# A change to a kernel

A Trainium2 kernel in Tile. Each change is traced through the code before it is run; then its result is given, and at the end why.

## The inputs

From the reference program:

~~~python
D_MODEL = 2048
BATCH = 1
SEQ = 256
DEPTH = 1
MIX_WIDTH = D_MODEL
ATTN_WIDTH = D_MODEL // 2
HEAD_DIM = 128
N_HEADS = ATTN_WIDTH // HEAD_DIM
DILATION_PATTERNS = ((128, 1), (512, 4), (2048, 16))
SSM_WIDTH = MIX_WIDTH - ATTN_WIDTH
SSM_GROUP = 16
N_SSM_GROUPS = SSM_WIDTH // SSM_GROUP
STATE_DIM = 64
SSM_CHUNK = 128
IN_WIDTH = 3 * ATTN_WIDTH + SSM_WIDTH
D_FF = 4 * D_MODEL
N_MOD = 6
EPS = 1e-6
DT_MIN = 1e-3
DT_MAX = 1e-1
kernel_name = "hymba_dilated_attn_s5_sqrelu_adaln"
_drawn_inputs = setup_inputs
def setup_inputs(seed: int = 0) -> dict:
    key = jax.random.key(seed)
    ks = jax.random.split(key, 26)
    f32 = jnp.float32
    nrm = lambda k, shape, scale: jax.random.normal(k, shape, f32) * scale
    G, P = N_SSM_GROUPS, STATE_DIM
    lam_im_base = jnp.pi * jnp.arange(P, dtype=f32)
    return {
        "x": nrm(ks[0], (BATCH, SEQ, D_MODEL), 1.0),
        "c": nrm(ks[1], (BATCH, D_MODEL), 1.0),
        "w_ada": nrm(ks[2], (DEPTH, D_MODEL, N_MOD * D_MODEL), 0.5 * D_MODEL ** -0.5),
        "b_ada": nrm(ks[3], (DEPTH, N_MOD * D_MODEL), 0.01),
        "norm1_g": 1.0 + nrm(ks[4], (DEPTH, D_MODEL), 0.01),
        "w_in": nrm(ks[5], (DEPTH, D_MODEL, IN_WIDTH), D_MODEL ** -0.5),
        "q_norm_g": 1.0 + nrm(ks[6], (DEPTH, HEAD_DIM), 0.01),
        "k_norm_g": 1.0 + nrm(ks[7], (DEPTH, HEAD_DIM), 0.01),
        "lam_re": -0.5 + nrm(ks[8], (DEPTH, G, P), 0.01),
        "lam_im": lam_im_base + nrm(ks[9], (DEPTH, G, P), 0.01),
        "log_step": jax.random.uniform(ks[10], (DEPTH, G), f32, math.log(DT_MIN), math.log(DT_MAX)),
        "b_re": nrm(ks[11], (DEPTH, G, P, SSM_GROUP), (2.0 * SSM_GROUP) ** -0.5),
        "b_im": nrm(ks[12], (DEPTH, G, P, SSM_GROUP), (2.0 * SSM_GROUP) ** -0.5),
        "c_re": nrm(ks[13], (DEPTH, G, SSM_GROUP, P), (2.0 * P) ** -0.5),
        "c_im": nrm(ks[14], (DEPTH, G, SSM_GROUP, P), (2.0 * P) ** -0.5),
        "d_skip": nrm(ks[15], (DEPTH, SSM_WIDTH), 1.0),
        "w_glu": nrm(ks[16], (DEPTH, SSM_WIDTH, SSM_WIDTH), SSM_WIDTH ** -0.5),
        "b_glu": nrm(ks[17], (DEPTH, SSM_WIDTH), 0.01),
        "attn_out_g": 1.0 + nrm(ks[18], (DEPTH, ATTN_WIDTH), 0.01),
        "ssm_out_g": 1.0 + nrm(ks[19], (DEPTH, SSM_WIDTH), 0.01),
        "w_out": nrm(ks[20], (DEPTH, MIX_WIDTH, D_MODEL), MIX_WIDTH ** -0.5),
        "norm2_g": 1.0 + nrm(ks[21], (DEPTH, D_MODEL), 0.01),
        "w_ff1": nrm(ks[22], (DEPTH, D_MODEL, D_FF), D_MODEL ** -0.5),
        "w_ff2": nrm(ks[23], (DEPTH, D_FF, D_MODEL), D_FF ** -0.5),
    }
def setup_inputs(seed=0):
    import zlib
    import numpy as np
    out = dict(_drawn_inputs(seed))
    spreads = {}
    factors = {'b_ada': 3.083,
     'norm1_g': 8.0,
     'q_norm_g': 8.0,
     'k_norm_g': 8.0,
     'lam_re': 64.0,
     'lam_im': 32.736,
     'log_step': 37.864,
     'b_re': 46.384,
     'b_im': 48.6,
     'c_re': 43.232,
     'c_im': 49.12,
     'b_glu': 49.342,
     'attn_out_g': 60.601,
     'ssm_out_g': 58.832,
     'norm2_g': 36.619}
    for name, (base, spread) in spreads.items():
        noise = np.random.default_rng([zlib.crc32(name.encode()), seed]).standard_normal(out[name].shape)
        drawn = base * np.exp(spread * noise) if base else spread * noise
        out[name] = __import__('jax').numpy.asarray(drawn.astype(out[name].dtype))
    for name, factor in factors.items():
        out[name] = (out[name] * factor).astype(out[name].dtype)
    return out
~~~

## The kernel

This version passes the check below. Parts that the changes do not touch are left out, as marked.

~~~python
import math
import numpy as np
import concourse.bacc as bacc
import concourse.bass as bass
import concourse.tile as tile
from concourse import bass_utils, mybir
F32 = mybir.dt.float32
F32R = mybir.dt.float32r
I32 = mybir.dt.int32
AF = mybir.ActivationFunctionType
ALU = mybir.AluOpType
PSUM = bass.MemoryType.PSUM
P = 128
SEQ = 256
DM = 2048
AW = 1024
HD = 128
NH = 8
DFF = 8192
EPS = 1e-6
RQ = 4
NB = 512
RAW = 5
RINGS = (('Q', 'K'), ('raw',), ('T0', 'PD', 'raw', 'raw'), ('T0', 'raw', 'raw'), ('raw',), ('HA', 'U', 'WB0'), ('HA', 'PD'))
PUMPS = (2.0, 2.0, 1.0, 1.0, 1.0, 1.0, 1.0, 0.5, 0.5, 2.5, 1.0, 2.0, 1.0, 0.5)
COLS = {}
_o = 0
for _n, _w in (
    ("b_ada", 96), ("n1g", 16), ("n2g", 16), ("aog", 8), ("sog", 8), ("bglu", 8), ("qg", 1), ("kg", 1),
    ("c", 16), ("d", 8), ("lam_re", 32), ("lam_im", 32), ("log_step", 32),
):
    COLS[_n] = slice(_o, _o + _w)
    _o += _w
NCOLS = _o
SUB = [0, 2, 1, 3]
PE_BLOCKS = (0, 1, 4, 5, 10, 11, 12, 16)
ADA_ORDER = (4, 0, 5, 1, 6, 2, 7, 3, 8, 9, 10, 11, 12, 16, 13, 17, 14, 18, 15, 19, 20, 21, 22, 23)
def _patterns():
# ... lines 39 to 41 left out
    for off, qt, keys in ((0, tok[0], tok[0]), (128, tok[1], tok.reshape(-1))):
        d = qt[:, None] - keys[None, :]
        n = np.zeros(d.shape, np.int64)
        for window, dil in ((128, 1), (512, 4), (2048, 16)):
# ... lines 46 to 49 left out
    eye = np.eye(P, dtype=np.float32)
    return np.concatenate([eye, eye[:, 0:32] + eye[:, 32:64] + eye[:, 64:96] + eye[:, 96:], dist, lnc], axis=1)
def _layout(a):
    f = lambda n: np.asarray(a[n], np.float32)
    cols = lambda v: np.ascontiguousarray(v.reshape(-1, P).T)
    x = f("x")[0].reshape(2, 32, 4, DM)[:, :, SUB].transpose(0, 2, 1, 3).reshape(SEQ, DM)
    chan = np.arange(AW).reshape(4, 8, 2, 16).transpose(0, 2, 1, 3).reshape(AW)
    state = lambda v: v.reshape(32, 2, 64).transpose(1, 2, 0).reshape(P, 32)
    small = np.concatenate(
        [
            cols(f("b_ada")[0]), cols(f("norm1_g")[0]), cols(f("norm2_g")[0]), cols(f("attn_out_g")[0]),
            cols(f("ssm_out_g")[0][chan]), cols(f("b_glu")[0][chan]), cols(f("q_norm_g")[0]), cols(f("k_norm_g")[0]),
            cols(f("c")[0]),
            f("d_skip")[0].reshape(8, 4, 32).transpose(1, 2, 0).reshape(P, 8),
            state(f("lam_re")[0]), state(f("lam_im")[0]),
            state(np.repeat(f("log_step")[0][:, None], 64, axis=1)),
        ],
        axis=1,
    )
    def wt(w):
        k, n = w.shape
        return w.reshape(k // 512, 4, P, n // 512, 512).transpose(0, 3, 2, 1, 4)
    def wp(w):
        k, n = w.shape
        return w.reshape(k // 512, 4, P, n // 256, 2, P).transpose(3, 0, 2, 4, 1, 5).reshape(n // 256, k // 512, P, 2, 512)
    w_ada = f("w_ada")[0]
    blocks = []
    for b in range(24):
        wb = w_ada[:, 512 * b : 512 * b + 512]
        if b in PE_BLOCKS:
            blocks.append(wb.reshape(4, 4, P, 512).transpose(0, 2, 1, 3).reshape(4, P, DM))
        else:
            blocks.append(wb.T.reshape(4, P, DM))
    w_in = f("w_in")[0]
    w_in = np.concatenate([w_in[:, 3 * AW :], w_in[:, : 3 * AW]], axis=1)
    bb = np.stack([f("b_re")[0], f("b_im")[0]]).reshape(2, 32, 2, 64, 16).transpose(2, 3, 0, 1, 4)
    cc = np.stack([f("c_re")[0], f("c_im")[0]]).reshape(2, 32, 2, 16, 64).transpose(2, 4, 0, 1, 3)
    out = {
        "small": small,
        "consts": _patterns(),
        "cbc": np.broadcast_to(f("c")[0], (P, DM)),
        "xT": x.T.reshape(16, P, SEQ).transpose(1, 0, 2),
        "w_ada": np.stack(blocks),
        "w_in": wt(w_in),
        "w_glu": wt(f("w_glu")[0][chan][:, chan]),
        "w_out": wp(np.concatenate([f("w_out")[0][:AW], f("w_out")[0][AW:][chan]])),
        "w_ff1": wp(f("w_ff1")[0]),
        "w_ff2": wp(f("w_ff2")[0]),
        "bb": bb.reshape(P, 2, 2, 16, 16).transpose(0, 2, 1, 3, 4),
        "cc": cc.reshape(P, 2, 32, 16),
    }
    return {k: np.ascontiguousarray(v) for k, v in out.items()}
class _K:
    def __init__(self, nc, tc, I, out, pools):
        self.nc, self.tc, self.I, self.out = nc, tc, I, out
        self.sb, self.ps = pools
        self.n = 0
    def t(self, tag, shape, dt=F32, bufs=1):
        self.n += 1
        return self.sb.tile(list(shape), dt, name=f"{tag}_{self.n}", tag=tag, bufs=bufs)
    def acc(self):
        self.n += 1
        return self.ps.tile([P, NB], F32, name=f"acc_{self.n}", tag="acc", bufs=4)
    def tr(self):
        self.n += 1
        return self.ps.tile([P, NB], F32, name=f"tr_{self.n}", tag="tr", bufs=4)
    def tt(self, out, a, b, op, eng=None):
        return (eng or self.nc.vector).tensor_tensor(out, a, b, op=op)
    def mul(self, out, a, b, eng=None):
        return self.tt(out, a, b, ALU.mult, eng)
    def add(self, out, a, b, eng=None):
        return self.tt(out, a, b, ALU.add, eng)
    def sub(self, out, a, b, eng=None):
        return self.tt(out, a, b, ALU.subtract, eng)
    def ts(self, out, a, s1, op0, s2=None, op1=None, eng=None):
        e = eng or self.nc.vector
        if op1 is None:
            e.tensor_scalar(out, a, s1, None, op0=op0)
        else:
            e.tensor_scalar(out, a, s1, s2, op0=op0, op1=op1)
    def stt(self, out, a, s, b, op0, op1, accum=None):
        if accum is None:
            self.nc.vector.scalar_tensor_tensor(out, a, s, b, op0=op0, op1=op1)
        else:
            self.nc.vector.scalar_tensor_tensor(out, a, s, b, op0=op0, op1=op1, accum_out=accum)
    def copy(self, out, a, scale=1.0):
        self.last_act = self.nc.scalar.activation(out, a, AF.Copy, scale=scale).ins
    def rsqrt(self, out, v, tmp, tmp2):
        nc = self.nc
        nc.scalar.activation(tmp, v, AF.Sqrt)
        nc.vector.reciprocal(out, tmp)
        self.mul(tmp, out, out)
        self.mul(tmp2, tmp, v)
        self.ts(tmp2, tmp2, -0.5, ALU.mult, 1.5, ALU.add)
        return self.mul(out, out, tmp2)
    def split(self, hi, lo, v):
        self.copy(hi, v)
        return self.sub(lo, v, hi.bitcast(F32))
    def raw(self, src, tag="raw"):
        raw = self.t(tag, [P, 2, NB], bufs=RAW if tag == "raw" else 1)
        self.nc.sync.dma_start(raw, src)
        return raw
    def load_w(self, src):
        parts = []
        for j in range(2):
            raw = self.raw(src[:, 2 * j : 2 * j + 2])
            hi = self.t("wh", [P, 2, NB], F32R, bufs=3)
            lo = self.t("wl", [P, 2, NB], F32R, bufs=3)
            self.split(hi, lo, raw)
            parts.append((hi, lo))
        return lambda kk: (parts[kk // 2][0][:, kk % 2, :], parts[kk // 2][1][:, kk % 2, :])
    def mm3(self, ps, xh, xl, wh, wl, start, stop):
        mm = self.nc.tensor.matmul
        mm(ps, xh, wh, start=start, stop=False)
        mm(ps, xh, wl, start=False, stop=False)
        mm(ps, xl, wh, start=False, stop=stop)
def _body(nc, tc, I, out, sb, ps):
    k = _K(nc, tc, I, out, (sb, ps))
    t, tr = k.t, k.tr
    mul, add, sub, ts, stt, copy = k.mul, k.add, k.sub, k.ts, k.stt, k.copy
    mm = nc.tensor.matmul
    small = t("small", [P, NCOLS])
    nc.sync.dma_start(small, I["small"])
    col = {n: small[:, s] for n, s in COLS.items()}
    xTf = t("XT", [P, 16, SEQ])
    for j in range(4):
# ... lines 176 to 178 left out
    ident, ident4 = idents[:, 0:P], idents[:, P:]
    c0 = t("T0", [P, 2, 32, 16])
    cbc = t("cbc", [P, DM])
    ones = t("ones", [P, 1])
    nc.vector.memset(ones, 1.0)
    sigc = t("sigc", [P, 16])
    nc.scalar.activation(sigc, col["c"], AF.Sigmoid)
    cpad = t("cpad", [P, 16, 32])
    nc.vector.memset(cpad, 0.0)
    mul(cpad[:, :, 0:1].rearrange("p a b -> p (a b)"), sigc, col["c"])
    mod = t("mod", [P, 96])
    first = [t(tag, [P, 4, NB]) for tag in ("Q", "K", "U", "V")]
    for tag in ("TO", "CA"):
        w = t(tag, [P, 8, NB])
        first += [w[:, 0:4], w[:, 4:8]]
    ring = {"tags": ("raw",), "i": 0, "first": 0}
    def ada_raw(src):
        if ring["first"] < 8:
            raw = first[ring["first"]]
            ring["first"] += 1
            nc.sync.dma_start(raw, src.rearrange("p (a n) -> p a n", a=4))
            return [raw]
        ring["i"] += 1
        tag = ring["tags"][ring["i"] % len(ring["tags"])]
        if tag not in ("raw", "T0"):
            raw = t(tag, [P, 4, NB])
            nc.sync.dma_start(raw, src.rearrange("p (a n) -> p a n", a=4))
            return [raw]
        return [k.raw(src[:, 2 * NB * i : 2 * NB * i + 2 * NB].rearrange("p (a n) -> p a n", a=2), tag) for i in range(2)]
    def ada_pieces(b):
        c4 = slice(4 * b, 4 * b + 4)
        if b in PE_BLOCKS:
            acc = tr()
            for g in range(4):
                q = 0
                for raw in ada_raw(I["w_ada"][b, g]):
                    for i in range(raw.shape[1]):
                        k.last_ada = mm(
                            acc[32 * q : 32 * q + 32, :], cpad[:, 4 * g + q, :], raw[:, i, :],
                            start=g == 0, stop=g == 3,
                        ).ins
                        q += 1
                if g < 3:
                    yield
            rows = t("rows", [P, NB], bufs=2)
            copy(rows, acc)
            pc = tr()
            for j in range(4):
                mm(pc[:, j : j + 1], rows[:, 128 * j : 128 * j + 128], ones, start=True, stop=True)
            add(mod[:, c4], pc[:, 0:4], col["b_ada"][:, c4])
        else:
            part = t("adap", [P, 2, 4], bufs=2)
            for j in range(4):
                o = 0
                for i, raw in enumerate(ada_raw(I["w_ada"][b, j])):
                    n = raw.shape[1] * NB
                    rf = raw.rearrange("p a n -> p (a n)")
                    stt(rf, rf, 1.0, cbc[:, o : o + n], ALU.mult, ALU.mult, accum=part[:, i, j : j + 1])
                    o += n
                if i:
                    add(part[:, 0, j : j + 1], part[:, 0, j : j + 1], part[:, 1, j : j + 1])
                if j < 3:
                    yield
            add(mod[:, c4], part[:, 0], col["b_ada"][:, c4])
        yield
    state = {"left": 96, "gen": None, "due": 0.0}
    def pump(n=1, until=None):
        while n > 0 and state["left"] > (96 - until if until is not None else 0):
            if state["left"] % 4 == 0:
                state["gen"] = ada_pieces(ADA_ORDER[24 - state["left"] // 4])
            next(state["gen"])
            state["left"] -= 1
            n -= 1
    pump(3)
    rw = t("HB", [P, 4, SEQ])
    onek, sel = rw[:, 3, 0:32], rw[:, 3, P : 2 * P]
    nc.vector.memset(onek, 1.0 / DM)
    nc.vector.memset(sel, 1.0 / 32.0)
    pss, psb = tr(), tr()
    for j in range(16):
        sq = t("rows", [P, NB], bufs=2)[:, 0:SEQ]
        nc.scalar.activation(sq, xTf[:, j], AF.Square)
        q = 32 * (j % 4)
        with tc.issue_after(k.last_ada):
            mm(pss[q : q + 32, 0:SEQ], onek, sq, start=j < 4, stop=j >= 12)
    copy(rw[:, 1], pss[:, 0:SEQ])
    with tc.issue_after(k.last_ada):
        mm(psb[:, 0:SEQ], sel, rw[:, 1], start=True, stop=True)
    rbc = t("rbc", [P, SEQ])
    ts(rw[:, 0], psb[:, 0:SEQ], EPS, ALU.add)
    rbc_end = k.rsqrt(rbc, rw[:, 0], rw[:, 1], rw[:, 2]).ins
    g1c = t("g1c", [P, 16])
    hs = {}
    def make_h(kg):
        hs[kg] = t("HA" if kg % 2 == 0 else "HB", [P, 2, 4, SEQ], F32R)
        c4 = slice(4 * kg, 4 * kg + 4)
        stt(g1c[:, c4], mod[:, 16 + 4 * kg : 20 + 4 * kg], 1.0, col["n1g"][:, c4], ALU.add, ALU.mult)
        for kc in range(4 * kg, 4 * kg + 4):
            v = xTf[:, kc]
            mul(v, v, rbc)
            nc.scalar.activation(v, v, AF.Identity, bias=mod[:, kc : kc + 1], scale=g1c[:, kc : kc + 1])
            end = k.split(hs[kg][:, 0, kc % 4], hs[kg][:, 1, kc % 4], v)
        return end.ins
    accs = {}
    def w_in_part(pp, kg, n, first, last):
        w = k.load_w(I["w_in"][kg, n])
        for kk in range(4):
            wh, wl = w(kk)
            for m in range(2):
                tok = slice(P * m, P * m + P)
                k.mm3(
                    pp[m], hs[kg][:, 0, kk, tok], hs[kg][:, 1, kk, tok], wh, wl, first and kk == 0, last and kk == 3
                )
    def w_in_evict(pp, n):
        c = "uqkv"[n // 2]
        fresh = (c, n % 2) not in accs
        accs[c, n % 2] = True
        if c not in accs:
            accs[c] = t(c.upper(), [P, 2, AW])
        for m in range(2):
            d = accs[c][:, m, NB * (n % 2) : NB * (n % 2) + NB]
            if fresh:
                copy(d, pp[m])
            else:
                add(d, pp[m], d)
    def w_in_block(n, kgs):
        pp = [k.acc(), k.acc()]
        for kg in kgs:
            w_in_part(pp, kg, n, kg == kgs[0], kg == kgs[-1])
            yield
        w_in_evict(pp, n)
    def w_in_pair(n, kgs):
        pp = [[k.acc(), k.acc()] for _ in range(2)]
        for kg in kgs:
            for i in range(2):
                w_in_part(pp[i], kg, n + i, kg == kgs[0], kg == kgs[-1])
                if kg == kgs[-1]:
                    w_in_evict(pp[i], n + i)
                yield
    sm = t("sm", [P, 5, 32])
    LOG2E, LN2H, LN2L, MAG = 1.4426950408889634, 0.693145751953125, 1.428606765330187e-06, 12582912.0
    apow = t("apow", [P, 4, 2, 2, 32])
    s5 = {}
    def s5_small():
        tmp = t("HA", [P, 14, 32])
        T = [tmp[:, i] for i in range(7)]
        I0 = t("smi", [P, 32], I32)
        def exp_parts(z, pm, p2):
            zc, n, r = T[0], T[1], T[2]
            ts(zc, z, -87.33, ALU.max, 88.0, ALU.min)
            ts(n, zc, LOG2E, ALU.mult, MAG, ALU.add)
            ts(n, n, -MAG, ALU.add)
# ... lines 331 to 388 left out
    def s5_powers():
        px, py = s5["ar"], s5["ai"]
        tmp = t("s5t", [P, 4, 32])
        T = [tmp[:, i] for i in range(4)]
# ... lines 393 to 402 left out
    def cmul(dr, di, sv, xr, xi, X, Y, conj):
        bc2 = lambda v: v[:, None, :, None].to_broadcast([P, 2, v.shape[1], 16])
        mul(X, sv, bc2(xr))
        mul(Y, sv, bc2(xi))
        if conj:
            add(dr, X[:, 0], Y[:, 1])
            sub(di, X[:, 1], Y[:, 0])
        else:
            sub(dr, X[:, 0], Y[:, 1])
            add(di, X[:, 1], Y[:, 0])
    def pad_write(dst, src):
        for gp in range(2):
            pr = slice(64 * gp, 64 * gp + 64)
            copy(dst(gp)[pr], src[pr])
# ... lines 417 to 421 left out
    def b_step(d, w, X, Y):
        rr = slice(16 * w, 16 * w + 16)
        xr, xi = (s5["ar"], s5["ai"]) if d else (s5["fr"], s5["fi"])
        cmul(bpow[w][:, d, 0], bpow[w][:, d, 1], bpow[w][:, (d + 3) % 4], xr[:, rr], xi[:, rr], X, Y, False)
# ... lines 426 to 439 left out
    def ca_step(d, X, Y, rr=slice(0, 32)):
        if d == 0:
            ts(c0[:, 1], c0[:, 1], -1.0, ALU.mult)
        cv = ca[:, rr, :, d - 1, :].rearrange("p r i j -> p i r j") if d else c0[:, :, rr]
        nv = ca[:, rr, :, d, :].rearrange("p r i j -> p i r j")
        cmul(nv[:, 0], nv[:, 1], cv, s5["ar"][:, rr], s5["ai"][:, rr], X, Y, True)
# ... lines 446 to 474 left out
    def state_in():
        H = t("XT", [P, 2, 32, 64])
        nc.gpsimd.memset(H[:, :, :, 0:1].rearrange("p i r c -> p i (r c)"), 0.0)
        for r2 in range(0, 32, 4):
            pt = tr()
            pv = pt.rearrange("p (r i c) -> p r i c", r=4, i=2)
            for r in range(r2, r2 + 4):
                for ri in range(2):
                    mm(pv[:, r - r2, ri], wb[r // 8][:, r % 8, ri], u2[:, :, r, :], start=True, stop=True)
            copy(H[:, :, r2 : r2 + 4, 1:64].rearrange("p i r c -> p r i c"), pv[:, :, :, 0:63])
        return H
# ... lines 486 to 498 left out
    def scan():
        for lvl in range(3):
            st = 2 << lvl
            scan_step(lvl, st - 1, 64 // st, st)
        for c in range(15, 64, 8):
            scan_step(3, c, 1, 1)
        for lvl in (2, 1, 0):
            st = 2 << lvl
            scan_step(lvl, st + st // 2 - 1, 64 // st - 1, st)
    def pump_at(i, until=96):
        state["due"] += PUMPS[i]
        n = int(state["due"] + 1e-6)
        state["due"] -= n
        pump(n, until)
    def run(gen, i):
        for _ in gen:
            pump_at(i)
# ... lines 516 to 577 left out
    for n in (0, 1):
        run(w_in_block(n, [3]), 6)
    ring["tags"] = RINGS[4]
    u2 = t("PD", [P, 2, 32, 32])
    for ch in range(2):
        nc.vector.transpose(u2[:, ch].rearrange("p r c -> p (r c)"), accs["u"][:, ch])
    H = state_in()
    scan()
# ... lines 586 to 592 left out
    for i in range(8):
        j, m, h = i // 4, i // 2 % 2, i % 2
        sqs = t("rows", [P, NB], bufs=2)
        nc.scalar.activation(sqs, qk[j][:, m, NB * h : NB * h + NB], AF.Square)
        nc.vector.reduce_sum(
            qss[:, 0, 4 * i : 4 * i + 4], sqs.rearrange("p (h e) -> p h e", h=4), axis=mybir.AxisListType.X
        )
    ts(qss[:, 0], qss[:, 0], 1.0 / HD, ALU.mult, EPS, ALU.add)
    k.rsqrt(qss[:, 1], qss[:, 0], qss[:, 2], qss[:, 3])
    for j in range(2):
        for m in range(2):
            v = qk[j][:, m].rearrange("p (h e) -> p h e", h=NH)
            mul(v, v, qss[:, 1, 16 * j + 8 * m : 16 * j + 8 * m + 8, None].to_broadcast([P, NH, HD]))
    qg = t("qg", [P, 1])
    ts(qg, col["qg"], -(HD ** -0.5), ALU.mult)
    slopes = [2.0 ** (-(h + 1)) for h in range(NH)]
    ring["tags"] = RINGS[5]
    yv = t("WB1", [P, 2, 32, 32])
    qkT = t("WB2", [P, 2, 2, 2, SEQ])
# ... lines 612 to 615 left out
    nc.sync.dma_start(bw[:, 2:4].rearrange("p a n -> p (a n)"), I["consts"][:, P + 32 :])
    def y_block(r8):
        pt = k.acc()
        pv = pt.rearrange("p (r c) -> p r c", r=8)
        for r in range(r8, r8 + 8):
            mm(pv[:, r - r8], toep[:, r].rearrange("p g s j -> p (g s j)"), u2[:, :, r, :], start=True, stop=False)
            for ri in range(2):
                for gp in range(2):
                    pr = slice(64 * gp, 64 * gp + 64)
                    mm(
                        pv[pr, r - r8], ca[pr, r, ri].rearrange("p s j -> p (s j)"), H[pr, ri, r, :],
                        start=False, stop=ri == 1,
                    )
        copy(yv[:, :, r8 : r8 + 8], pt.rearrange("p (r h c) -> p h r c", r=8, h=2))
    def att_scores(hp):
        for j in range(2):
            pt = tr()
            for e in range(2):
                for m in range(2):
                    h = 2 * hp + e
                    nc.tensor.transpose(
                        pt[:, 256 * e + P * m : 256 * e + P * m + P], qk[j][:, m, HD * h : HD * h + HD], ident
                    )
            nc.scalar.activation(
                qkT[:, hp % 2, j].rearrange("p e n -> p (e n)"), pt, AF.Copy, scale=qg if j == 0 else col["kg"]
            )
        for e in range(2):
            h = 2 * hp + e
            bias = bw[:, e]
            stt(bias, dist, slopes[h], lnc, ALU.mult, ALU.add)
            qT, kT = qkT[:, hp % 2, 0, e], qkT[:, hp % 2, 1, e]
            pq = tr()
            mm(pq[:, 0:128], qT[:, 0:128], kT[:, 0:128], start=True, stop=True)
            mm(pq[:, 128:384], qT[:, 128:256], kT, start=True, stop=True)
            sc = pw[:, 2 * (hp % 2) + e]
            den = t("den", [P, 6], bufs=4)
            for i, sl in enumerate((slice(0, 128), slice(128, 384))):
                nc.vector.tensor_tensor_reduce(
                    sc[:, sl], pq[:, sl], bias[:, sl], 1.0, 3e38, op0=ALU.add, op1=ALU.min, accum_out=den[:, i : i + 1]
                )
                nc.scalar.activation(
                    sc[:, sl], sc[:, sl], AF.Exp, bias=den[:, i : i + 1], scale=-1.0, accum_out=den[:, 2 + i : 3 + i]
                )
            nc.vector.reciprocal(den[:, 4:6], den[:, 2:4])
            for i, sl in enumerate((slice(0, 128), slice(128, 384))):
                ts(sc[:, sl], sc[:, sl], den[:, 4 + i : 5 + i], ALU.mult)
    def att_values(hp):
        po = k.acc()
        for e in range(2):
            h = 2 * hp + e
            sc = pw[:, 2 * (hp % 2) + e]
            pp = tr()
            for i in range(3):
                nc.tensor.transpose(pp[:, P * i : P * i + P], sc[:, P * i : P * i + P], ident)
            pT = pts[e]
            copy(pT, pp[:, 0:384])
            vh = lambda m: va[:, m, HD * h : HD * h + HD]
            o = 256 * e
            mm(po[:, o : o + 256], vh(0), pT[:, 0:256], start=True, stop=False)
            mm(po[:, o + 128 : o + 256], vh(1), pT[:, 256:384], start=False, stop=True)
        nc.scalar.activation(asq[:, min(hp, 1)], po, AF.Square)
        if hp:
# ... lines 678 to 680 left out
    def branch_rstd(sqv, o):
        pn = tr()
        nh = sqv.shape[1]
        for m in range(2):
            for h in range(nh):
                mm(pn[:, m : m + 1], sqv[:, h, P * m : P * m + P], ones, start=h == 0, stop=h == nh - 1)
        ts(rs[:, 1, o : o + 2], pn[:, 0:2], 1.0 / AW, ALU.mult, EPS, ALU.add)
        k.rsqrt(rs[:, 0, o : o + 2], rs[:, 1, o : o + 2], rs[:, 2, o : o + 2], rs[:, 3, o : o + 2])
# ... lines 689 to 701 left out
    for rb in range(4):
# ... lines 703 to 712 left out
        )
        k.split(yg_h[:, sl].rearrange("p g n -> p (g n)"), yg_l[:, sl].rearrange("p g n -> p (g n)"), g)
    sq2 = t("WB0", [P, 8, SEQ])
    for n in range(2):
        pz = [p[:, 0:SEQ] for p in (k.acc(), k.acc(), k.acc(), k.acc())]
        for kg in range(2):
            w = k.load_w(I["w_glu"][kg, n])
            pump_at(10)
            for kk in range(4):
                c = 4 * kg + kk
                wh, wl = w(kk)
                for e in range(4):
                    o, sl = pz[e], slice(P * e, P * e + P)
                    mm(o, wh[:, sl], yg_h[:, c], start=c == 0, stop=False)
                    mm(o, wh[:, sl], yg_l[:, c], start=False, stop=False)
                    mm(o, wl[:, sl], yg_h[:, c], start=False, stop=c == 7)
        for e in range(4):
            o = pz[e]
            oc = 4 * n + e
            sg = t("rows", [P, NB], bufs=2)[:, 0:SEQ]
            nc.scalar.activation(sg, o, AF.Sigmoid, bias=col["bglu"][:, oc : oc + 1])
            mul(yg[:, oc], sg, yg[:, oc])
            nc.scalar.activation(sq2[:, oc], yg[:, oc], AF.Square)
        att_scores(1 + n)
        if n == 0:
            ring["tags"] = RINGS[6]
            att = t("U", [P, NH, SEQ])
        att_values(n)
    def row_bcast(dst, cols):
        pg = tr()
        for m in range(2):
            mm(pg[:, P * m : P * m + P], cols[:, m : m + 1].to_broadcast([P, P]), ident, start=True, stop=True)
        nc.vector.tensor_copy(dst, pg[:, 0:SEQ])
    def branch_scale(tags, v, g, sqv, o):
        branch_rstd(sqv, o)
        rb = t("rbc", [P, SEQ])
        row_bcast(rb, rs[:, 0, o : o + 2])
        b = [t(tag, [P, 8 // len(tags), 2, SEQ], F32R) for tag in tags]
        b = [w[:, c] for w in b for c in range(8 // len(tags))]
        for c in range(8):
            stt(v[:, c], v[:, c], g[:, c : c + 1], rb, ALU.mult, ALU.mult)
            k.split(b[c][:, 0], b[c][:, 1], v[:, c])
        return b
    xss = branch_scale(("CA",), yg, col["sog"], sq2, 2)
    pump(99, until=48)
    z = t("XT", [P, 16, SEQ])
    for j in range(4):
        nc.sync.dma_start(z[:, 4 * j : 4 * j + 4], I["xT"][:, 4 * j : 4 * j + 4])
    def load_p(src):
        w = k.raw(src)
        hi = t("wh", [P, 2, 4, P], F32R, bufs=3)
        lo = t("wl", [P, 2, 4, P], F32R, bufs=3)
        flat = lambda v: v.rearrange("p e k n -> p e (k n)")
        k.split(flat(hi), flat(lo), w)
        return hi, lo
    def pair_part(pp, src, xs, first, last):
        hi, lo = load_p(src)
        for e in range(2):
            for kk in range(4):
                mm(pp[e], hi[:, e, kk], xs[kk].rearrange("p s n -> p (s n)"), start=first and kk == 0, stop=False)
            for kk in range(4):
                mm(pp[e][:, 0:SEQ], lo[:, e, kk], xs[kk][:, 0], start=False, stop=last and kk == 3)
    def pair_bank(bank, src, xs, first, last):
        hi, lo = load_p(src)
        for e in range(2):
            o = bank[:, SEQ * e : SEQ * e + SEQ]
            for kk in range(4):
                mm(o, hi[:, e, kk], xs[kk][:, 0], start=first and e + kk == 0, stop=False)
                mm(o, hi[:, e, kk], xs[kk][:, 1], start=False, stop=False)
            for kk in range(4):
                mm(o, lo[:, e, kk], xs[kk][:, 0], start=False, stop=last and e + kk == 4)
    def w_out_pair(half, x8, np_):
        bank = k.acc()
        for kg in range(2):
            xs = x8[4 * kg : 4 * kg + 4]
            pair_bank(bank, I["w_out"][np_, 2 * half + kg], xs, kg == 0, kg == 1)
        for e in range(2):
            c = 2 * np_ + e
            stt(z[:, c], bank[:, SEQ * e : SEQ * e + SEQ], mod[:, 32 + c : 33 + c], z[:, c], ALU.mult, ALU.add)
    for np_ in range(8):
        w_out_pair(1, xss, np_)
# ... lines 794 to 796 left out
        if np_ == 1:
            att_values(3)
            xat = branch_scale(("Q", "K"), att, col["aog"], asq[:, 0].rearrange("p (e n) -> p e n", e=2), 0)
        if np_ % 2:
            pump_at(11)
    pn2 = tr()
    nsq = [t("V", [P, 8, SEQ]), t("WB0", [P, 8, SEQ])]
    for np_ in range(8):
        w_out_pair(0, xat, np_)
        if np_ % 2:
            pump_at(12, 64)
        sq = nsq[np_ // 4][:, 2 * (np_ % 4) : 2 * (np_ % 4) + 2]
        nc.scalar.activation(sq, z[:, 2 * np_ : 2 * np_ + 2], AF.Square)
        for e in range(2):
            for m in range(2):
                mm(
                    pn2[:, m : m + 1], sq[:, e, P * m : P * m + P], ones,
                    start=np_ + e + m == 0, stop=np_ + e + m == 9,
                )
    n2 = t("n2", [P, 4, 2])
    ts(n2[:, 1], pn2[:, 0:2], 1.0 / DM, ALU.mult, EPS, ALU.add)
    k.rsqrt(n2[:, 0], n2[:, 1], n2[:, 2], n2[:, 3])
    r2 = t("rbc", [P, SEQ])
    row_bcast(r2, n2[:, 0])
    h2 = [t("TO", [P, 8, 2, SEQ], F32R), t("CA", [P, 8, 2, SEQ], F32R)]
    h2 = [h2[c // 8][:, c % 8] for c in range(16)]
    g2c = t("g2c", [P, 16])
    def make_h2(kg):
        pump(99, until=56 + 8 * kg)
        c4 = slice(4 * kg, 4 * kg + 4)
        stt(g2c[:, c4], mod[:, 64 + 4 * kg : 68 + 4 * kg], 1.0, col["n2g"][:, c4], ALU.add, ALU.mult)
        for c in range(4 * kg, 4 * kg + 4):
            if c % 2 == 0:
                vv = t("rows", [P, 2, SEQ], bufs=2)
            v = vv[:, c % 2]
            stt(v, z[:, c], g2c[:, c : c + 1], r2, ALU.mult, ALU.mult)
            sh = mod[:, 48 + c : 49 + c]
            nc.scalar.activation(h2[c][:, 0], v, AF.Identity, bias=sh)
            stt(h2[c][:, 1], v, sh, h2[c][:, 0].bitcast(F32), ALU.add, ALU.subtract)
    pump(99, until=64)
    ring["tags"] = ("raw",)
    slots = [t(s, [P, 4, 2, SEQ], F32R) for s in ("HA", "U", "WB1", "HB", "V", "WB0", "Q", "K")]
    def ff1_slot(np_):
        return slots[np_ // 2 % 8][:, 2 * (np_ % 2) : 2 * (np_ % 2) + 2]
    pa = [t("WB2", [P, 4, NB]), t("WB3", [P, 4, NB]), t("PD", [P, 4, NB]), t("T0", [P, 2, NB])]
    part = [pa[i // 4][:, i % 4] for i in range(14)] + [t("cpad", [P, NB]), t("apow", [P, NB])]
    def ff1_half(base):
        banks = [tr() for _ in range(4)] + [k.acc() for _ in range(4)]
        for kg in range(2):
            if base == 0:
                make_h2(kg)
            for i in range(8):
                pair_bank(banks[i], I["w_ff1"][base + i, kg], h2[4 * kg : 4 * kg + 4], kg == 0, kg == 1)
                pump_at(13, 80)
        for i in range(8):
            copy(part[base + i], banks[i])
    def ff1(np_):
        pp = [k.acc(), k.acc()]
        if np_ % 2 == 0:
            pump(1)
        kgs = range(2, 4) if np_ < 16 else range(4)
        for kg in kgs:
            pair_part(pp, I["w_ff1"][np_, kg], h2[4 * kg : 4 * kg + 4], kg == kgs[0], kg == 3)
        aa = ff1_slot(np_)
        v = t("rows", [P, 2, SEQ], bufs=2)
        for e in range(2):
            if np_ < 16:
                add(v[:, e], pp[e][:, SEQ : 2 * SEQ], part[np_][:, SEQ * e : SEQ * e + SEQ])
            else:
                copy(v[:, e], pp[e][:, SEQ : 2 * SEQ])
            add(v[:, e], pp[e][:, 0:SEQ], v[:, e])
        stt(v, v, 0.0, v, ALU.max, ALU.mult)
        copy(aa[:, :, 0], v)
        sub(aa[:, :, 1], v, aa[:, :, 0].bitcast(F32))
    def ff2(G, np_):
        pp = [k.acc(), k.acc()]
        for kg in range(4):
            a = slots[(4 * G + kg) % 8]
            pair_part(pp, I["w_ff2"][np_, 4 * G + kg], [a[:, kk] for kk in range(4)], kg == 0, kg == 3)
        for e in range(2):
            c = 2 * np_ + e
            y = y2[c]
            for s in (1, 0):
                p = pp[e][:, SEQ * s : SEQ * s + SEQ]
                if G == 3:
                    stt(y, p, mod[:, 80 + c : 81 + c], y, ALU.mult, ALU.add)
                elif G == 0 and s == 1:
                    copy(y, p)
                else:
                    add(y, p, y)
            if G == 3:
                nc.sync.dma_start(out[c], y)
    ff1_half(0)
    ff1_half(8)
    make_h2(2)
    make_h2(3)
    for np_ in range(8):
        ff1(np_)
    y2 = [t("WB2", [P, 8, SEQ]), t("WB3", [P, 8, SEQ])]
    y2 = [y2[c // 8][:, c % 8] for c in range(16)]
    for G in range(4):
        if G < 3:
            for np_ in range(2):
                ff1(8 * G + 8 + np_)
        if G == 3:
            pump(99)
            for c in range(16):
                stt(y2[c], y2[c], mod[:, 80 + c : 81 + c], z[:, c], ALU.mult, ALU.add)
        for np_ in range(8):
            ff2(G, np_)
        if G < 3:
            for np_ in range(2, 8):
                ff1(8 * G + 8 + np_)
def _build(arrays):
    nc = bacc.Bacc("TRN2", target_bir_lowering=False, num_devices=1)
    I = {
        n: nc.dram_tensor(n, a.shape, mybir.dt.from_np(a.dtype), kind="ExternalInput").ap() for n, a in arrays.items()
    }
    out = nc.dram_tensor("out_0_dram", (16, P, SEQ), F32, kind="ExternalOutput").ap()
    with tile.TileContext(nc, schedule_with_timeline_sim=True) as tc:
        with tc.tile_pool(name="sb", bufs=1) as sb, tc.tile_pool(name="ps", bufs=1, space=PSUM) as ps:
            _body(nc, tc, I, out, sb, ps)
    return nc
def kernel(**inputs):
    arrays = _layout(inputs)
    nc = _build(arrays)
    r = bass_utils.run_bass_kernel_spmd(nc, [arrays], core_ids=[0])
    got = r.results[0]["out_0_dram"]
    got = got.reshape(DM, SEQ).T.reshape(2, 4, 32, DM)[:, SUB].transpose(0, 2, 1, 3).reshape(1, SEQ, DM)
    return np.ascontiguousarray(got)
~~~

## The check

Each version is built for the chip and then run in the instruction-level simulator with its race detector on. The run must end, and the outputs must be finite and agree with the reference within bounds. A version can fail by a data race, a semaphore race, a deadlock, NaN or inf, wrong values, a read of memory that it has not written, or a refusal by the build. The simulator fills memory that was never written with NaN and refuses most reads of bytes that still belong to an earlier tile. Tile gives a tile its slot at its first write; tiles of one tag take their slots in the order in which the code first writes them, while other ready work may be reordered; a deadlock over slots is found when the kernel is built. The race detector takes semaphore waits and drains, with what follows from them, as order. Queue order serves between TensorE's matmuls and transposes, except in the row-tile case below; on another engine it does not order a compute instruction's write after an earlier compute instruction's read, whatever the distance. It also counts as data races, when nothing orders them, two engines on one PSUM bank and 32-partition quadrant, reads included; two matmuls from different row tiles of one tiling mode into one bank and quadrant; and two Pool instructions in which different Q7 cores both read or both write the same 16 partitions, the cores being counted from each operand's start partition. A wait on an engine's compute instruction covers its earlier compute instructions. Most reads of SBUF or PSUM bytes last written under another tensor's name are refused, padding included.

## Change 1, to the kernel above

~~~diff
--- before.py
+++ after.py
@@ -1,3 +1,4 @@
+import contextlib
 import math
 import numpy as np
 import concourse.bacc as bacc
@@ -21,8 +22,9 @@
 RQ = 4
 NB = 512
 RAW = 5
-RINGS = (('Q', 'K'), ('raw',), ('T0', 'PD', 'raw', 'raw'), ('T0', 'raw', 'raw'), ('raw',), ('HA', 'U', 'WB0'), ('HA', 'PD'))
-PUMPS = (2.0, 2.0, 1.0, 1.0, 1.0, 1.0, 1.0, 0.5, 0.5, 2.5, 1.0, 2.0, 1.0, 0.5)
+PLACES = ("Q", "K", "U", "V", "TO", "CA", "PD", "HA", "WB0")
+RINGS = (('Q', 'K'), ('raw',), ('PD', 'raw', 'raw'), ('raw',), ('raw',), ('HA', 'U', 'WB0'), ('HA', 'PD'))
+PUMPS = (2.0, 2.0, 1.0, 1.0, 1.0, 1.0, 1.0, 0.5, 0.5, 2.5, 1.0, 2.0, 1.0, 0.4)
 COLS = {}
 _o = 0
 for _n, _w in (
@@ -103,8 +105,11 @@
     def __init__(self, nc, tc, I, out, pools):
         self.nc, self.tc, self.I, self.out = nc, tc, I, out
         self.sb, self.ps = pools
+        self.drain = None
         self.n = 0
     def t(self, tag, shape, dt=F32, bufs=1):
+        if self.drain and tag in PLACES:
+            self.drain()
         self.n += 1
         return self.sb.tile(list(shape), dt, name=f"{tag}_{self.n}", tag=tag, bufs=bufs)
     def acc(self):
@@ -144,7 +149,9 @@
         return self.mul(out, out, tmp2)
     def split(self, hi, lo, v):
         self.copy(hi, v)
-        return self.sub(lo, v, hi.bitcast(F32))
+        r = self.sub(lo, v, hi.bitcast(F32))
+        self.last_split = r.ins
+        return r
     def raw(self, src, tag="raw"):
         raw = self.t(tag, [P, 2, NB], bufs=RAW if tag == "raw" else 1)
         self.nc.sync.dma_start(raw, src)
@@ -162,7 +169,7 @@
         mm = self.nc.tensor.matmul
         mm(ps, xh, wh, start=start, stop=False)
         mm(ps, xh, wl, start=False, stop=False)
-        mm(ps, xl, wh, start=False, stop=stop)
+        self.last_main = mm(ps, xl, wh, start=False, stop=stop).ins
 def _body(nc, tc, I, out, sb, ps):
     k = _K(nc, tc, I, out, (sb, ps))
     t, tr = k.t, k.tr
@@ -205,51 +212,68 @@
             nc.sync.dma_start(raw, src.rearrange("p (a n) -> p a n", a=4))
             return [raw]
         return [k.raw(src[:, 2 * NB * i : 2 * NB * i + 2 * NB].rearrange("p (a n) -> p a n", a=2), tag) for i in range(2)]
-    def ada_pieces(b):
+    def behind(name):
+        ins = getattr(k, name, None)
+        return tc.issue_after(ins) if ins is not None else contextlib.nullcontext()
+    accs_ada = {}
+    def ada_piece(b, g):
         c4 = slice(4 * b, 4 * b + 4)
+        raws = ada_raw(I["w_ada"][b, g])
+        yield
         if b in PE_BLOCKS:
-            acc = tr()
-            for g in range(4):
-                q = 0
-                for raw in ada_raw(I["w_ada"][b, g]):
+            if g == 0:
+                accs_ada[b] = tr()
+            acc = accs_ada[b]
+            q = 0
+            with behind("last_main"):
+                for raw in raws:
                     for i in range(raw.shape[1]):
                         k.last_ada = mm(
                             acc[32 * q : 32 * q + 32, :], cpad[:, 4 * g + q, :], raw[:, i, :],
                             start=g == 0, stop=g == 3,
                         ).ins
                         q += 1
-                if g < 3:
-                    yield
-            rows = t("rows", [P, NB], bufs=2)
-            copy(rows, acc)
-            pc = tr()
-            for j in range(4):
-                mm(pc[:, j : j + 1], rows[:, 128 * j : 128 * j + 128], ones, start=True, stop=True)
-            add(mod[:, c4], pc[:, 0:4], col["b_ada"][:, c4])
+            if g == 3:
+                rows = t("rows", [P, NB], bufs=2)
+                copy(rows, acc)
+                pc = tr()
+                for j in range(4):
+                    mm(pc[:, j : j + 1], rows[:, 128 * j : 128 * j + 128], ones, start=True, stop=True)
+                add(mod[:, c4], pc[:, 0:4], col["b_ada"][:, c4])
         else:
-            part = t("adap", [P, 2, 4], bufs=2)
-            for j in range(4):
-                o = 0
-                for i, raw in enumerate(ada_raw(I["w_ada"][b, j])):
+            if g == 0:
+                accs_ada[b] = t("adap", [P, 2, 4], bufs=2)
+            part = accs_ada[b]
+            o = 0
+            with behind("last_split"):
+                for i, raw in enumerate(raws):
                     n = raw.shape[1] * NB
                     rf = raw.rearrange("p a n -> p (a n)")
-                    stt(rf, rf, 1.0, cbc[:, o : o + n], ALU.mult, ALU.mult, accum=part[:, i, j : j + 1])
+                    stt(rf, rf, 1.0, cbc[:, o : o + n], ALU.mult, ALU.mult, accum=part[:, i, g : g + 1])
                     o += n
                 if i:
-                    add(part[:, 0, j : j + 1], part[:, 0, j : j + 1], part[:, 1, j : j + 1])
-                if j < 3:
-                    yield
-            add(mod[:, c4], part[:, 0], col["b_ada"][:, c4])
+                    add(part[:, 0, g : g + 1], part[:, 0, g : g + 1], part[:, 1, g : g + 1])
+                if g == 3:
+                    add(mod[:, c4], part[:, 0], col["b_ada"][:, c4])
         yield
-    state = {"left": 96, "gen": None, "due": 0.0}
+    state = {"left": 96, "due": 0.0}
+    pending = []
+    def drain():
+        while pending:
+            next(pending.pop(0))
     def pump(n=1, until=None):
+        drain()
         while n > 0 and state["left"] > (96 - until if until is not None else 0):
-            if state["left"] % 4 == 0:
-                state["gen"] = ada_pieces(ADA_ORDER[24 - state["left"] // 4])
-            next(state["gen"])
+            drain()
+            i = 96 - state["left"]
+            piece = ada_piece(ADA_ORDER[i // 4], i % 4)
+            next(piece)
+            pending.append(piece)
             state["left"] -= 1
             n -= 1
+    k.drain = drain
     pump(3)
+    drain()
     rw = t("HB", [P, 4, SEQ])
     onek, sel = rw[:, 3, 0:32], rw[:, 3, P : 2 * P]
     nc.vector.memset(onek, 1.0 / DM)
@@ -270,14 +294,19 @@
     g1c = t("g1c", [P, 16])
     hs = {}
     def make_h(kg):
+        drain()
         hs[kg] = t("HA" if kg % 2 == 0 else "HB", [P, 2, 4, SEQ], F32R)
         c4 = slice(4 * kg, 4 * kg + 4)
         stt(g1c[:, c4], mod[:, 16 + 4 * kg : 20 + 4 * kg], 1.0, col["n1g"][:, c4], ALU.add, ALU.mult)
         for kc in range(4 * kg, 4 * kg + 4):
             v = xTf[:, kc]
-            mul(v, v, rbc)
-            nc.scalar.activation(v, v, AF.Identity, bias=mod[:, kc : kc + 1], scale=g1c[:, kc : kc + 1])
-            end = k.split(hs[kg][:, 0, kc % 4], hs[kg][:, 1, kc % 4], v)
+            sh = mod[:, kc : kc + 1]
+            stt(v, v, g1c[:, kc : kc + 1], rbc, ALU.mult, ALU.mult)
+            hi = hs[kg][:, 0, kc % 4]
+            k.last_act = nc.scalar.activation(hi, v, AF.Identity, bias=sh).ins
+            end = nc.vector.scalar_tensor_tensor(
+                hs[kg][:, 1, kc % 4], v, sh, hi.bitcast(F32), op0=ALU.add, op1=ALU.subtract
+            )
         return end.ins
     accs = {}
     def w_in_part(pp, kg, n, first, last):
@@ -622,10 +651,10 @@
             for ri in range(2):
                 for gp in range(2):
                     pr = slice(64 * gp, 64 * gp + 64)
-                    mm(
+                    k.last_main = mm(
                         pv[pr, r - r8], ca[pr, r, ri].rearrange("p s j -> p (s j)"), H[pr, ri, r, :],
                         start=False, stop=ri == 1,
-                    )
+                    ).ins
         copy(yv[:, :, r8 : r8 + 8], pt.rearrange("p (r h c) -> p h r c", r=8, h=2))
     def att_scores(hp):
         for j in range(2):
@@ -755,6 +784,7 @@
         return b
     xss = branch_scale(("CA",), yg, col["sog"], sq2, 2)
     pump(99, until=48)
+    drain()
     z = t("XT", [P, 16, SEQ])
     for j in range(4):
         nc.sync.dma_start(z[:, 4 * j : 4 * j + 4], I["xT"][:, 4 * j : 4 * j + 4])
@@ -771,7 +801,7 @@
             for kk in range(4):
                 mm(pp[e], hi[:, e, kk], xs[kk].rearrange("p s n -> p (s n)"), start=first and kk == 0, stop=False)
             for kk in range(4):
-                mm(pp[e][:, 0:SEQ], lo[:, e, kk], xs[kk][:, 0], start=False, stop=last and kk == 3)
+                k.last_main = mm(pp[e][:, 0:SEQ], lo[:, e, kk], xs[kk][:, 0], start=False, stop=last and kk == 3).ins
     def pair_bank(bank, src, xs, first, last):
         hi, lo = load_p(src)
         for e in range(2):
@@ -780,7 +810,7 @@
                 mm(o, hi[:, e, kk], xs[kk][:, 0], start=first and e + kk == 0, stop=False)
                 mm(o, hi[:, e, kk], xs[kk][:, 1], start=False, stop=False)
             for kk in range(4):
-                mm(o, lo[:, e, kk], xs[kk][:, 0], start=False, stop=last and e + kk == 4)
+                k.last_main = mm(o, lo[:, e, kk], xs[kk][:, 0], start=False, stop=last and e + kk == 4).ins
     def w_out_pair(half, x8, np_):
         bank = k.acc()
         for kg in range(2):
@@ -823,6 +853,7 @@
     g2c = t("g2c", [P, 16])
     def make_h2(kg):
         pump(99, until=56 + 8 * kg)
+        drain()
         c4 = slice(4 * kg, 4 * kg + 4)
         stt(g2c[:, c4], mod[:, 64 + 4 * kg : 68 + 4 * kg], 1.0, col["n2g"][:, c4], ALU.add, ALU.mult)
         for c in range(4 * kg, 4 * kg + 4):
@@ -834,6 +865,7 @@
             nc.scalar.activation(h2[c][:, 0], v, AF.Identity, bias=sh)
             stt(h2[c][:, 1], v, sh, h2[c][:, 0].bitcast(F32), ALU.add, ALU.subtract)
     pump(99, until=64)
+    drain()
     ring["tags"] = ("raw",)
     slots = [t(s, [P, 4, 2, SEQ], F32R) for s in ("HA", "U", "WB1", "HB", "V", "WB0", "Q", "K")]
     def ff1_slot(np_):
@@ -850,14 +882,28 @@
                 pump_at(13, 80)
         for i in range(8):
             copy(part[base + i], banks[i])
+    def ff1_rest(base):
+        banks = [tr() for _ in range(4)] + [k.acc() for _ in range(4)]
+        for kg in range(2, 4):
+            make_h2(kg)
+            for i in range(8):
+                pair_bank(banks[i], I["w_ff1"][base + i, kg], h2[4 * kg : 4 * kg + 4], kg == 2, kg == 3)
+                pump_at(13, 80)
+        for i in range(8):
+            v = t("rows", [P, 2, SEQ], bufs=2)
+            add(v.rearrange("p e n -> p (e n)"), banks[i], part[base + i])
+            ff1_square(v, base + i)
+    def ff1_square(v, np_):
+        aa = ff1_slot(np_)
+        stt(v, v, 0.0, v, ALU.max, ALU.mult)
+        copy(aa[:, :, 0], v)
+        sub(aa[:, :, 1], v, aa[:, :, 0].bitcast(F32))
     def ff1(np_):
         pp = [k.acc(), k.acc()]
-        if np_ % 2 == 0:
-            pump(1)
+        pump(1 if np_ % 2 == 0 else 0)
         kgs = range(2, 4) if np_ < 16 else range(4)
         for kg in kgs:
             pair_part(pp, I["w_ff1"][np_, kg], h2[4 * kg : 4 * kg + 4], kg == kgs[0], kg == 3)
-        aa = ff1_slot(np_)
         v = t("rows", [P, 2, SEQ], bufs=2)
         for e in range(2):
             if np_ < 16:
@@ -865,9 +911,7 @@
             else:
                 copy(v[:, e], pp[e][:, SEQ : 2 * SEQ])
             add(v[:, e], pp[e][:, 0:SEQ], v[:, e])
-        stt(v, v, 0.0, v, ALU.max, ALU.mult)
-        copy(aa[:, :, 0], v)
-        sub(aa[:, :, 1], v, aa[:, :, 0].bitcast(F32))
+        ff1_square(v, np_)
     def ff2(G, np_):
         pp = [k.acc(), k.acc()]
         for kg in range(4):
@@ -888,10 +932,7 @@
                 nc.sync.dma_start(out[c], y)
     ff1_half(0)
     ff1_half(8)
-    make_h2(2)
-    make_h2(3)
-    for np_ in range(8):
-        ff1(np_)
+    ff1_rest(0)
     y2 = [t("WB2", [P, 8, SEQ]), t("WB3", [P, 8, SEQ])]
     y2 = [y2[c // 8][:, c % 8] for c in range(16)]
     for G in range(4):
@@ -900,6 +941,7 @@
                 ff1(8 * G + 8 + np_)
         if G == 3:
             pump(99)
+            drain()
             for c in range(16):
                 stt(y2[c], y2[c], mod[:, 80 + c : 81 + c], z[:, c], ALU.mult, ALU.add)
         for np_ in range(8):
~~~

### Trace

1. Hunks in order.
 - `contextlib` import.
 - `PLACES`. `RINGS[2]` and `RINGS[3]` lose `T0`. `PUMPS[13]` goes from 0.5 to 0.4.
 - `_K.drain`; `t()` drains when the tag is in `PLACES`.
 - `split` records `last_split`; `mm3`, `y_block`, `pair_part` and `pair_bank` record `last_main`.
 - `ada_pieces` becomes `ada_piece(b, g)`: DMA load, `yield`, consume later. Touches `raw`, ring tags, `adap`, `rows`, `tr` and `mod`.
 - `pump` holds one piece in `pending`; `drain()` is added after `pump(3)`, in `make_h`, after `pump(99, until=48)`, in `make_h2`, after `until=64`, and at G == 3.
 - `make_h`: fused scale, ACT writes `hi`, DVE writes `lo`.
 - `ff1_rest(0)` replaces `make_h2(2)`, `make_h2(3)` and eight `ff1` calls. It uses all 4 `tr` and 4 `acc` banks.
 - `ff1_square` is factored out; `ff1` calls `pump(1 if np_ % 2 == 0 else 0)`.

2. Re-entrancy. `drain` pops a piece before `next(...)`. The resumed half calls `t("rows")`, `t("adap")` and `tr()`, and none of these is in `PLACES`. The first half may call `t("PD")` through `ada_raw`, which calls `drain`, but `pump` has just run `drain()` and appends only after `next(piece)`. So `pending` is empty and no running generator is re-entered. `k.drain` is None while `first` is built. Piece `i` maps to `ADA_ORDER[i // 4], i % 4` with i = 0..95, and the second `next` meets the final `yield`, so no StopIteration.

3. First trips. `pump(3)`: pieces 0, 1 and 2 are block 4 with g = 0, 1, 2. Piece 0 loads; pieces 1 and 2 each load after the previous one is consumed; the explicit `drain()` consumes piece 2. `k.last_ada` therefore exists before `with tc.issue_after(k.last_ada)`. `behind("last_main")` finds no attribute and gives a nullcontext. `accs_ada[4]` is set at g = 0 and read at g = 1.

4. Is `mod` written before each read? `make_h(kg)` drains first and the number of pieces loaded is as before. `w_out_pair` reads columns 32..47, blocks 8..11, order indices 8..11, pieces 32..47, covered by `pump(99, until=48)` and `drain()`. `make_h2(2)` needs blocks 14 and 18, indices 16 and 17, pieces 64..71: `until=72`, then `drain()`. `make_h2(3)` needs blocks 15 and 19, up to piece 79: `until=80`. G == 3 reads 80..95 after `pump(99)` and `drain()`. No missing write.

5. Can `raw` (5 slots) lock? A pending piece holds two raw tiles. Their consumers stand behind `last_main` or `last_split`, which are earlier in the code and may need later raw tiles. Each `k.raw` of a main load is consumed by its `k.split` at once, so in program order at most 2 + 1 tiles are live. In `w_in_part` one pump follows each two raw loads. In `ff1_half` and `ff1_rest` one load stands between pumps. In `ff1` at an even `np_` a piece is left pending over 2 or 4 loads, and the next odd call's `pump(0)` drains it; the eight `ff2` calls never run with a piece pending, since the last `ff1` before each group is odd (9, 15, 17, ...). With the `w_out` pumps the ring is `('HA', 'PD')`, so `raw` is not held. All added edges point from earlier to later code. Closed.

6. Single-slot ring tags. A ring tile pending while a main tile of the same tag is created is drained by `t()`. But the slot is taken at the first write. `sq2 = t("WB0")` is requested before `pump_at(10)`, with `RINGS[5]` = HA, U, WB0 still active. Suppose the piece loaded at n = 0, kg = 1 takes WB0. Its consumer is now traced only at `att = t("U")`, after `nc.scalar.activation(sq2[:, oc], ...)` in the same iteration. Formerly it was traced before. So the `sq2` write waits for a release whose reader comes later in the code. Is there a cycle?

7. Following step 6. A vector consumer needs its DMA, `cbc`, `adap` (2 slots) and `last_split`, which is the `w_glu` split of kg = 1 and needs no `sq2`. A PE consumer needs `cpad`, a `tr` bank and `last_main`, from `y_block` or earlier; at g = 3 it needs a `rows` slot after the four `sg` tiles, released by their `mul`s into `yg`. `att_scores(1)`, between, takes `tr` banks and writes `qkT`, `bw`, `pw` and `den`; it never reads `sq2`. The first reader of `sq2` is `branch_rstd`, much later. So only the `Square` writes wait, other ready work passes them, and the release arrives. Whether WB0 is the chosen tag rests on unprinted pump counts. A delay, no printed cycle, though this is the weakest point.

8. Other tags. `u2 = t("PD")` is made when ring 4 is `('raw',)`, so nothing takes PD afterwards until `RINGS[6]`, set after the printed `y_block` definition's users of `u2` by the old order too. `nsq` uses V and WB0 while ring 6 is HA, PD. The `slots` and `pa` tiles (HA, PD and the rest) are created after `pump(99, until=64)` and `drain()`, with the ring set to raw. `part` reuses `cpad`, whose last reader is a PE block: blocks 12 and 16 are indices 12 and 13, pieces 48..55, consumed by then. `T0` no longer serves a ring, which relaxes the main `T0` tiles.

9. PSUM slots. During `w_out` half 0, `pn2` is live and no PE block is loaded: 1 of 4 `tr`. From piece 56 on no PE block remains, so `ff1_half` and `ff1_rest` may hold all four `tr` banks. `make_h2` takes no PSUM.

10. `ff1_rest(0)`. kg = 2: start at `first and e + kk == 0` clears the bank's bits. The e = 1 half then overwrites on clear bits, as the Trainium skill's PSUM page says of a matmul without `first_mm`. kg = 3 adds. Layout: e at `SEQ * e`, the same as `part[i]` copied whole from a bank in `ff1_half`; `v` flattened "p (e n)" agrees. The operands are one PSUM and one SBUF, fp32, 512 wide: legal. `ff1_slot(0..7)` gives HA, U, WB1 and HB, two pairs each. `part[0..7]` in WB2 and WB3 is consumed here; `y2` takes those tags afterwards, while `part[8..15]` (PD, T0, cpad, apow) stays for `ff1(8..15)`. Each bank is read only after its own last matmul, with Tile waits.

11. Pump count: 48 × 0.4 = 19.2, above the 16 pieces 64..79, capped by `until=80`. The even `ff1` calls from 8 to 30 give 12 pieces and `pump(99)` the last four.

12. `make_h`. v = x·g·rbc; `hi` = F32R(v + sh); `lo` = (v + sh) − hi. The old version gave x·rbc·g + sh split the same way; rounding differs by fp32 ulps. `g1c[:, kc]` is written just above. Scalars are [P, 1] pointers and both SBUF inputs start at partition 0, so there is no cross-quadrant pair. `xTf` is overwritten in place and `z` is reloaded from DRAM. `end` is still a DVE instruction and `last_act` an ACT one, so `issue_after` users find the same engines.

13. Added ordering edges remove no waits. The ada matmuls keep their four column quadrants with `start=g == 0` on each, in one private bank. Interleaving them behind other matmuls touches other banks. No new engine pair shares a bank.

14. Weighing. No certain fault is found. The riskiest access is the `sq2` first write against a pending WB0 ring tile, closed by `att = t("U")`, which traces the reader with no dependence on `sq2`. A slot deadlock there, or at an unprinted place of the same pattern, is the remaining risk. The forecast is that the version passes.

Verdict before the run: it passes the check (chance of passing: 80 in 100).

### Result

The version passed the check. It also gave the right result on a Trainium2 chip.

## Why change 1 passed

A near version deadlocked:

~~~text
DeadlockException: Deadlock detected!
Tile wh_484_2802 (needed by I-2804, InstActivation from kernel.py::137) is waiting for a slot of tag 'wh' of pool 'sb' (bufs=3); all of that tag's slots are held by wh_473_2729, wh_476_2735, wh_481_2796.
Tile raw_541_3209 (needed by I-3210, InstDMACopy from kernel.py::153) is waiting for a slot of tag 'raw' of pool 'sb' (bufs=5); all of that tag's slots are held by raw_483_2800, raw_505_2934, raw_508_2940, raw_512_3000, raw_515_3006.
Tile PD_572_3455 (needed by I-3456, InstDMACopy from kernel.py::208) is waiting for a slot of tag 'PD' of pool 'sb' (bufs=1); all of that tag's slots are held by PD_520_3024.
[cut]
~~~

From that version to this one:

~~~diff
--- before.py
+++ after.py
@@ -23,4 +23,5 @@
 NB = 512
 RAW = 5
+PLACES = ("Q", "K", "U", "V", "TO", "CA", "PD", "HA", "WB0")
 RINGS = (('Q', 'K'), ('raw',), ('PD', 'raw', 'raw'), ('raw',), ('raw',), ('HA', 'U', 'WB0'), ('HA', 'PD'))
 PUMPS = (2.0, 2.0, 1.0, 1.0, 1.0, 1.0, 1.0, 0.5, 0.5, 2.5, 1.0, 2.0, 1.0, 0.4)
@@ -105,6 +106,9 @@
         self.nc, self.tc, self.I, self.out = nc, tc, I, out
         self.sb, self.ps = pools
+        self.drain = None
         self.n = 0
     def t(self, tag, shape, dt=F32, bufs=1):
+        if self.drain and tag in PLACES:
+            self.drain()
         self.n += 1
         return self.sb.tile(list(shape), dt, name=f"{tag}_{self.n}", tag=tag, bufs=bufs)
@@ -268,4 +272,5 @@
             state["left"] -= 1
             n -= 1
+    k.drain = drain
     pump(3)
     drain()
~~~

The easiest place to break is a deferred reader of a one-slot ring tile. `ada_piece` issues the DMA into a tag such as `Q`, `U`, `WB0` or `PD`, yields, and is read only at the next drain, behind the `last_main` or `last_split` recorded by then. If main code first makes and writes a tile of that tag, the write waits for the reader. The reader may then be tied to a matmul or split that needs the blocked write. For example, the copy in `w_in_evict` frees an `acc` bank that later matmuls need.

`if self.drain and tag in PLACES: self.drain()` traces the reader before `t()` hands out the tile, so its edge can only reach older work.

The near version lacks this hook, `PLACES` and `k.drain = drain`. Its build stopped with `wh_484_2802`, `raw_541_3209` and `PD_572_3455` waiting. `PD_572_3455` is needed by a DMA and waits on `PD_520_3024`. The full `wh` and `raw` tags are probably consequences. The list is cut, and no printed entry shows a main tile waiting for a slot that a ring tile holds, so the place that closed the cycle is not identified.

The deciding rule comes from the code plus the build's slot rules: a slot is freed only after every access to its tile, the deferred reader included, and a reader traced late can land behind newer work, through an `issue_after` edge or through the order in which tiles of its own output's tag take their slots. No program existed for the near version, so nothing reached a chip.

The trace in hindsight. The forecast was right. The deciding parts were step 2, which showed that the drain cannot re-enter a generator, and step 6, which said that a pending ring tile is drained by `t()`. The trace did not say what breaks without that line, namely that the reader lands behind newer work needing the blocked write.

Step 5 is false in one place: "the last `ff1` before each group is odd (9, 15, 17, ...)". The last `ff1` before each `ff2` group is 9, 17, 25 and 31; 15 is followed by `ff1(16)`. The oddness holds.

The `sq2` doubt of steps 6 and 7 rested on unprinted pump counts; the pass shows that this schedule has no slot deadlock. Step 8's account of `u2` users rested partly on left-out lines.

To carry over. When a change splits a prefetch into load now and read later, with the reader ordered behind the newest main work, check each one-slot tag shared with main tiles: trace the pending reader before the main tile's first write, or show that the reader does not depend on work that needs that write.
